# Residual layers: attention, gated feed-forward, chunked delta-rule recurrence and differential attention

A Trainium2 kernel in raw Bass, and a series of changes to it. Each change is traced through the code, then its result is given.

Each engine runs its own program, and semaphores alone order them; a `Counts` object per engine tracks the value that the next wait must ask for, inside dynamic loops too. The recurrence runs 16 steps, four head groups of four 64-token chunks: three groups in a loop, the fourth unrolled. Over the steps PE multiplies into the banks `AUX[0]` to `AUX[3]`, ACT copies out `XS`, `US` and the result into `BET`, DVE masks blocks and updates the state `S`, GpSimd widens operands, and SP refills `TBD`. Operand blocks in `RAWW` come in two sets chosen by `m = c % 2`; `y_done` tells that PE has finished a step, and `y_out` that ACT has emptied `AUX[2]`. A group norm over `BET` follows, with temporaries in `GNT`, which reuses the memory of the recurrence's buffers.

## The inputs

The reference program's inputs, by name, type and shape:

~~~text
x: float32 [1, 256, 2048]
pre_mix_g: float32 [1, 2048]
w_in: float32 [1, 2048, 4096]
rel_bias: float32 [1, 8, 257]
pool_w: float32 [1, 4, 256, 256]
pool_scale: float32 [1, 1024]
w_o: float32 [1, 2048, 2048]
post_mix_g: float32 [1, 2048]
pre_ffn_g: float32 [1, 2048]
w_up: float32 [1, 2048, 11264]
conv_w: float32 [1, 3, 11264]
conv_b: float32 [1, 11264]
w_down: float32 [1, 5632, 2048]
post_ffn_g: float32 [1, 2048]
a_mu_proj_2: float32 [1, 4, 2048]
a_mu_lora_2: float32 [1, 2, 2048]
a_w_in_2: float32 [1, 4, 2048, 2048]
a_w0_2: float32 [1, 2048]
a_w1_2: float32 [1, 2048, 96]
a_w2_2: float32 [1, 96, 2048]
a_a0_2: float32 [1, 2048]
a_a1_2: float32 [1, 2048, 96]
a_a2_2: float32 [1, 96, 2048]
a_k_k_2: float32 [1, 2048]
a_k_a_2: float32 [1, 2048]
a_r_k_2: float32 [1, 32, 64]
a_gn_g_2: float32 [1, 2048]
a_gn_b_2: float32 [1, 2048]
a_w_out_2: float32 [1, 2048, 2048]
w_k_shared_2: float32 [2048, 2048]
w_v_shared_2: float32 [2048, 2048]
b_w_qg_2: float32 [1, 2048, 4096]
b_lambda_2: float32 [1, 4, 128]
b_subln_g_2: float32 [1, 256]
b_w_out_2: float32 [1, 2048, 2048]
ln_g_2: float32 [2, 2048]
ln_b_2: float32 [2, 2048]
~~~

## The kernel

This version passes the check below. Parts that the changes do not touch are left out, as marked.

~~~python
import math
from contextlib import ExitStack
import numpy as np
import concourse.bass as bass
from concourse import mybir
F32 = mybir.dt.float32
F32R = mybir.dt.float32r
ALU = mybir.AluOpType
ACT = mybir.ActivationFunctionType
AX = mybir.AxisListType
ds = bass.ds
P = 128
T = 256
D = 2048
KD = D // P
FF = 5632
KF = FF // P
HALF = D // 2
HT = HALF // P
CHUNK = 64
NCH = T // CHUNK
POOL_WINDOWS = (2, 4, 8, 16)
NEG = -1e30
NORM_EPS = 1e-6
LN_EPS = 1e-5
GN_EPS = 64e-5
SUBLN_EPS = 1e-5
ALPHA = 4.0 ** 0.25
DECAY = -math.exp(-0.5)
LAM_INIT = 0.8 - 0.6 * math.exp(-0.3)
LORA = 96
HEAD_SCALE = 128.0 ** -0.5
PARAMS = [("pre_mix_g", KD), ("post_mix_g", KD), ("pre_ffn_g", KD), ("post_ffn_g", KD),
# ... lines 34 to 37 left out
COL = {}
# ... lines 39 to 42 left out
N_PARAM = _n
CONSTS = [("ident", P), ("ones", P), ("headones", P), ("stack", CHUNK), ("flip", P),
          ("band", 2 * T), ("dist", 2 * T), ("invcount", 4 * T), ("scan", T), ("tri", 2 * 2 * CHUNK)]
CCOL = {}
_n = 0
for _name, _cols in CONSTS:
    CCOL[_name] = _n
    _n += _cols
N_CONST = _n
def constants():
    c = np.zeros((P, N_CONST), np.float32)
    def put(name, a):
        c[:, CCOL[name]:CCOL[name] + a.shape[1]] = a
    p = np.arange(P)[:, None]
    t = np.arange(T)[None]
    put("ident", np.eye(P))
    put("ones", np.ones((P, P)))
    put("headones", (p // 64 == np.arange(P)[None] // 64))
    put("stack", (p % 64 == np.arange(64)[None]))
    put("flip", np.eye(P)[::-1])
    q = [p, p + P]
    seen = [(t // CHUNK) <= (x // CHUNK) for x in q]
    put("band", np.concatenate([np.where(s, 0.0, NEG) for s in seen], 1))
    put("dist", np.concatenate([np.where(s, np.abs(x - t), -100 * NEG) for s, x in zip(seen, q)], 1))
    put("invcount", np.concatenate([np.repeat(1.0 / np.minimum(t + 1, w), P, 0) for w in POOL_WINDOWS], 1))
    put("scan", np.repeat((t % CHUNK != 0), P, 0))
    h, s = p // 64, p % 64
    col = np.arange(2 * CHUNK)[None]
    same = (col // 64) == h
    tc = col[:, :64]
    put("tri", np.concatenate([same & (col % 64 > s), tc > s, tc >= s], 1))
    return c
KU = 4
UNIT_COLS = 256
RAW = 8
SPL = 4
class Counts:
    def __init__(self, eng):
        self.eng, self.n, self.reg = eng, {}, None
    def __call__(self, sem, k=1, what=""):
        key = (sem.name, what)
        self.n[key] = self.n.get(key, 0) + k
        if self.reg is None:
            return self.n[key]
        self.used.add(key)
        return self.n[key] + self.reg * self.per[key]
    def total(self, sem, what=""):
        return self.n[(sem.name, what)]
    def loop(self, iters, per):
        return _Loop(self, iters, {(s.name, "") if not isinstance(s, tuple) else (s[0].name, s[1]): k for s, k in per.items()})
class _Loop:
    def __init__(self, counts, iters, per):
        self.c, self.iters, self.per = counts, iters, per
    def __enter__(self):
        self.cm = self.c.eng.Fori(0, self.iters)
        i = self.cm.__enter__()
        self.c.reg, self.c.per, self.c.used = i, self.per, set()
        self.start = dict(self.c.n)
        return i
    def __exit__(self, *exc):
        if exc[0] is not None:
            return False
        c = self.c
        for key in c.used:
            did = c.n[key] - self.start.get(key, 0)
            assert did == self.per[key], (key, did, self.per[key])
            c.n[key] = self.start.get(key, 0) + self.per[key] * self.iters
        c.reg = None
        return self.cm.__exit__(*exc)
def program(nc, h):
    root = ExitStack()
    sems = {}
    def sem(name):
        sems[name] = root.enter_context(nc.semaphore(name))
        return sems[name]
    def sb(scope, name, shape, dt=F32):
        return scope.enter_context(nc.sbuf_tensor(name, shape, dt))
    def dram(name, shape):
        return nc.dram_tensor(name, shape, F32, kind="Internal").ap()
    with root:
        PV = sb(root, "params", [P, N_PARAM])
        NFIX = CCOL["flip"]
        CF = sb(root, "consts", [P, NFIX + 4 * CHUNK])
        IDENT, ONES, HEADONES = (CF[:, CCOL[n]:CCOL[n] + P] for n in ("ident", "ones", "headones"))
        TRI2 = CF[:, NFIX:NFIX + P]
        TRI_S = CF[:, NFIX + P:NFIX + P + CHUNK]
        TRI_I = CF[:, NFIX + P + CHUNK:]
        STACK = CF[:, CCOL["stack"]:CCOL["stack"] + CHUNK]
        RAWW = sb(root, "raw_w", [P, RAW, KU, UNIT_COLS])
        WHI = sb(root, "w_hi", [P, SPL, KU, UNIT_COLS], F32R)
        WLO = sb(root, "w_lo", [P, SPL, KU, UNIT_COLS], F32R)
        X = sb(root, "x", [P, KD, T])
        def norm_buffers(scope, tag, deep=2):
            return (sb(scope, "sq" + tag, [P, deep, 4, T]), sb(scope, "ht" + tag, [P, deep, 4, T]),
                    sb(scope, "ms" + tag, [P, T]), sb(scope, "rstd" + tag, [P, T]))
        with ExitStack() as s1:
            B1H, B1L = (sb(s1, n, [P, KD, T], F32R) for n in ("mix_hi", "mix_lo"))
            Z = sb(s1, "z", [P, 2 * KD, T])
# ... lines 141 to 143 left out
            with ExitStack() as s2:
                VTOK = sb(s2, "v_tok", [P, 8, 2, P])
                HANK = sb(s2, "bias_hankel", [P, 8, 384])
                FLIP = sb(s2, "flip", [P, P])
                BAND = sb(s2, "band", [P, 2, T])
                SS = sb(s2, "scores", [P, 2, 2, T])
                PT = sb(s2, "probs_t", [P, 2, 384])
                ST = sb(s2, "softmax_stats", [P, 2, 4])
                INVC = sb(s2, "invcount", [P, 4, T])
                PA = sb(s2, "pool_a", [P, HT, T])
                PB = sb(s2, "pool_b", [P, HT, T])
                POOLW = sb(s2, "pool_w", [P, 4, 2, 2 * P])
        with ExitStack() as s1:
            B2H, B2L = (sb(s1, n, [P, KD, T], F32R) for n in ("ff_hi", "ff_lo"))
            Y = sb(s1, "y", [P, KD, T])
            A2H, A2L = (sb(s1, n, [P, KD, T], F32R) for n in ("h2_hi", "h2_lo"))
            N2 = norm_buffers(s1, "_2")
            CV = sb(s1, "conv", [P, 4, T])
            GE = sb(s1, "gate", [P, 2, T])
            HG = sb(s1, "gated", [P, 2, T])
        with ExitStack() as s1:
            R, K, V = (sb(s1, n, [P, KD, T]) for n in ("r", "k", "v"))
# ... lines 166 to 169 left out
            with ExitStack() as s2:
                KAP, BET, BON = (sb(s2, n, [P, KD, T]) for n in ("kappa", "beta", "bonus"))
                with ExitStack() as s3:
                    W2S = sb(s3, "lora_2", [LORA, 2, D])
                    LOW = sb(s3, "lora_low", [LORA, 2, T])
                with ExitStack() as s3:
                    FMB = sb(s3, "beta_k_v_blocks", [P, 2, 3, 4, P])
                    XS, US, S = (sb(s3, n, [P, 4, CHUNK]) for n in ("wkv_x", "wkv_u", "wkv_s"))
                    SBD, UBD = (sb(s3, n, [P, 4, P]) for n in ("wkv_s_blocks", "wkv_u_blocks"))
                    OUTER = sb(s3, "outer", [P, 1024])
                    GCE = sb(s3, "chunk_decay", [P, KD, NCH])
                with ExitStack() as s3:
                    GNT = sb(s3, "group_norm_temps", [P, 4, 4, T])
# ... lines 183 to 187 left out
        with ExitStack() as s1:
            A5H, A5L = (sb(s1, n, [P, KD, T], F32R) for n in ("x_hi", "x_lo"))
            KS5, VS5, Q5, G5 = (sb(s1, n, [P, KD, T]) for n in ("k_shared", "v_shared", "q_diff", "silu_g_diff"))
            DIST = sb(s1, "distance", [P, 2, T])
# ... lines 192 to 194 left out
            LAM = sb(s1, "lambda", [P, 4])
# ... lines 196 to 201 left out
        def tmp(n, sz=1):
            return RAWW[:, n // 4, n % 4, :]
        ACC = [root.enter_context(nc.psum_tensor(f"acc{i}", [P, 512], F32)) for i in range(4)]
        AUX = [root.enter_context(nc.psum_tensor(f"aux{i}", [P, 512], F32)) for i in range(4)]
# ... lines 206 to 247 left out
        s_done, s_ready, sbd_ready, ubd_ready = sem("wkv_s_done"), sem("wkv_s_ready"), sem("s_blocks"), sem("u_blocks")
        y_done, y_out = sem("wkv_y_done"), sem("wkv_y_out")
        g_loaded = sem("silu_g_loaded")
        gn_sum, gn_centred, gn_sq = sem("gn_sum"), sem("gn_centred"), sem("gn_squares")
# ... lines 252 to 260 left out
        FIRST_TILES = 2 * KD + KD + 2 * KF + 3 * KD
        ALL_TILES = FIRST_TILES + 4 * KD
        def gnt(kind, f):
            return GNT[:, kind, f % 4, :]
# ... lines 265 to 267 left out
        GROUPS = [(0, 16), (16, 16), (32, 12)]
        STREAMS = [(3, A3H, A3L, V), (0, B3H, B3L, R), (1, A3H, A3L, K), (2, B3H, B3L, V)]
        W1S = RAWW[:, 0:3, :, :].rearrange("p a b c -> p (a b c)").rearrange("p (w k n) -> p w k n", w=2, k=KD)
        SCAN = tmp(30)
        lt_dram, t_dram, g_dram = dram("lt_scratch", (P, CHUNK, CHUNK)), dram("t_scratch", (P, CHUNK, CHUNK)), dram("g_scratch", (P, KD, T))
        LT = RAWW[:, 0:4, :, :].rearrange("p a b c -> p (a b c)").rearrange("p (s t) -> p s t", t=CHUNK)
        TT = RAWW[:, 4:8, :, :].rearrange("p a b c -> p (a b c)").rearrange("p (s t) -> p s t", t=CHUNK)
        def blocks(m, kind):
            return RAWW[:, 4 * m + kind // 2, 2 * (kind % 2):2 * (kind % 2) + 2, :].rearrange("p a c -> p (a c)")\
                .rearrange("p (i c) -> p i c", i=4)
        KBD, TBD, AKK, BT, KT, VBD = 0, 1, 2, 3, 4, 5
        def small(m, n):
            return RAWW[:, 4 * m + 3, n, :].rearrange("p (i c) -> p i c", i=4)
        ARK, ARB, VC = 0, 1, 2
        def diag(x):
            return x.unsqueeze(2).broadcast_to([P, 4, 2, CHUNK])
        MASK4 = HEADONES.rearrange("p (o h t) -> p o h t", o=1, h=2).broadcast_to([P, 4, 2, CHUNK])
        @block.sync
        def _(sp):
            seen = Counts(sp)
            def weights(iters, at, ku=KU, kt0=0, k0=0):
                with seen.loop(iters, {lo_made: RAW}) as i:
                    for b in range(2):
                        w, col = at(i, b)
                        wk = w.rearrange("(k p) n -> p k n", p=P)
                        for q in range(4):
                            u = 4 * b + q
                            sp.wait_ge(lo_made, seen(lo_made))
                            sp.dma_start(RAWW[:, u, 0:ku, :],
                                         wk[:, kt0 + q * ku:kt0 + (q + 1) * ku, ds(col, UNIT_COLS)])\
                              .then_inc(landed[u], 16)
            for dst, src in ((PV[:, :], h["params"]), (CF[:, 0:NFIX], h["consts"][:, 0:NFIX]),
                             (CF[:, NFIX:], h["consts"][:, CCOL["tri"]:]),
                             (X[:, :, :], h["x_t"].rearrange("(k p) t -> p k t", p=P))):
                sp.dma_start(dst, src).then_inc(loaded, 16)
            weights(8, lambda i, b: (w_in, i * 512 + b * 256))
            weights(4, lambda i, b: (h["w_o"][0], i * 512 + b * 256))
            for t0, tiles in GROUPS:
                weights(tiles // 2, lambda i, b: (w_up, i * 256 + (t0 * P + b * FF)))
                weights(4, lambda i, b: (w_down, i * 512 + b * 256), ku=tiles // 4, kt0=t0)
            for s_, *_ in STREAMS:
                weights(4, lambda i, b: (h["a_w_in_2"][0, s_], i * 512 + b * 256))
            sp.wait_ge(lo_made, seen.total(lo_made) + RAW)
            for w, n in enumerate(("a_w1_2", "a_a1_2")):
                sp.dma_start(W1S[:, w, :, :], h[n][0].rearrange("(k p) n -> p k n", p=P)).then_inc(lora_in, 16)
            sp.dma_start(SCAN, h["consts"][:, CCOL["scan"]:CCOL["scan"] + T]).then_inc(lora_in, 16)
            sp.wait_ge(acc_free, 4 + ALL_TILES)
            for w, n in enumerate(("a_w2_2", "a_a2_2")):
                sp.dma_start(W2S[:, w, :], h[n][0]).then_inc(lora_in, 16)
            for f in range(KD):
                sp.wait_ge(lt_ready, f + 1)
                for hh in range(2):
                    dst = lt_dram[8 * f:8 * f + 8].rearrange("(c h) s t -> h s c t", h=2)[hh]
                    sp.dma_start(dst, (XS, US)[f % 2][64 * hh:64 * hh + 64, :, :]).then_inc(lt_stored[f % 2], 16)
            for m in range(2):
                sp.wait_ge(lt_stored[m], 16 * KD)
            sp.wait_ge(tile_done, KD)
            sp.wait_ge(pool_done, KD)
            sp.dma_start(LT, lt_dram).then_inc(inv_in, 16)
            sp.wait_ge(inverted, 1)
            sp.dma_start(t_dram, TT).then_inc(t_stored, 16)
            sp.wait_ge(t_stored, 16)
            def load_t(g, c):
                m = c % 2
                src = t_dram.rearrange("(f c h) s t -> c h s f t", c=NCH, h=2)
                for hh in range(2):
                    sp.dma_start(blocks(m, TBD)[64 * hh:64 * hh + 64, :, 64 * hh:64 * hh + 64], src[c, hh, :, ds(4 * g, 4), :])\
                      .then_inc(t_loaded[m], 16)
            sp.wait_ge(t_zero, 1)
            load_t(0, 0)
            load_t(0, 1)
            with seen.loop(3, {y_done: 4}) as g:
                for c in range(NCH):
                    sp.wait_ge(y_done, seen(y_done))
                    load_t(g + (c + 2) // NCH, (c + 2) % NCH)
            for c in range(2):
                sp.wait_ge(y_done, seen(y_done))
                load_t(3, c + 2)
            sp.wait_ge(y_done, 4 * NCH)
            sp.dma_start(G4[:, :, :], g_dram).then_inc(g_loaded, 16)
            weights(4, lambda i, b: (h["a_w_out_2"][0], i * 512 + b * 256))
            for w in (h["w_k_shared_2"], h["w_v_shared_2"]):
                weights(4, lambda i, b: (w, i * 512 + b * 256))
            weights(8, lambda i, b: (h["b_w_qg_2"][0], i * 512 + b * 256))
            weights(4, lambda i, b: (h["b_w_out_2"][0], i * 512 + b * 256))
            out = h["out"].rearrange("(k p) t -> p k t", p=P)
            for q in range(4):
                sp.wait_ge(xn_ready, 4 + q + 1)
                sp.dma_start(out[:, 4 * q:4 * q + 4, :], X[:, 4 * q:4 * q + 4, :]).then_inc(stored, 16)
            sp.wait_ge(stored, 64)
        @block.gpsimd
        def _(pool):
            seen = Counts(pool)
            pool.sem_inc(lo_made, RAW)
            pool.sem_inc(unit_done, SPL)
            pool.sem_inc(acc_free, 4)
            pool.sem_inc(sq_free, 2)
            pool.sem_inc(sc_free, 2)
            pool.wait_ge(acc_free, 4 + 32)
            band0 = CCOL["band"]
            for dst, src in ((HANK[:, :, :], h["bias_rows"]),
                             (FLIP[:, :], h["consts"][:, CCOL["flip"]:CCOL["flip"] + P]),
                             (BAND[:, :, :], h["consts"][:, band0:band0 + 2 * T].rearrange("p (q t) -> p q t", q=2)),
                             (INVC[:, :, :], h["consts"][:, CCOL["invcount"]:CCOL["invcount"] + 4 * T].rearrange("p (g t) -> p g t", g=4)),
                             (POOLW[:, :, :, :], h["pool_w"][0].rearrange("g (c p) d -> p g c d", p=P))):
                pool.dma_start(dst, src).then_inc(side, 16)
            def link(ins):
                ins.then_inc(gstep, 1)
                pool.wait_ge(gstep, seen(gstep))
            U = Z[:, 3 * HT:4 * HT, :]
            src, dst, first = U, PA, 0
            for n, w in enumerate(POOL_WINDOWS):
                r = w // 2
                link(pool.tensor_tensor(dst[:, first:, r:], src[:, first:, r:], src[:, first:, 0:T - r], ALU.add))
                link(pool.tensor_copy(dst[:, first:, 0:r], src[:, first:, 0:r]))
                src, dst, first = dst, (PB if dst is PA else PA), first + 2
            pool.wait_ge(side, 5 * 16)
            for g in range(4):
                W = (PA, PB)[g % 2][:, 2 * g:2 * g + 2, :]
                link(pool.tensor_tensor(W, W, INVC[:, g:g + 1, :].broadcast_to([P, 2, T]), ALU.mult))
                pool.tensor_tensor(W, W, U[:, 2 * g:2 * g + 2, :], ALU.subtract).then_inc(pooled, 1)
            pool.wait_ge(acc_free, 4 + FIRST_TILES + 16)
            pool.dma_start(g_dram, V[:, :, :]).then_inc(g_stored, 16)
            def widen(dst, src):
                return pool.tensor_tensor(dst.rearrange("p i (h t) -> p i h t", h=2), diag(src), MASK4, ALU.mult)
            for s_ in range(KD + 2):
                if s_ < KD:
                    f, p = s_, s_ % 2
                    pool.wait_ge(l_ready, f + 1)
                    if f >= 2:
                        pool.wait_ge(tile_done, f - 1)
                    pool.tensor_tensor(tmp(14 + p), tmp(12 + p), KAP[:, f, :], ALU.subtract).then_inc(lp_ready, 1)
                    pool.tensor_tensor(tmp(24 + p), BON[:, f, :], BET[:, f, :], ALU.mult).then_inc(b1_ready, 1)
                if 1 <= s_ < KD + 1:
                    f, p = s_ - 1, (s_ - 1) % 2
                    pool.wait_ge(decays, f + 1)
                    pool.wait_ge(rk_ready, f + 1)
                    pool.tensor_copy(GCE[:, f, :], tmp(16 + p).rearrange("p (c t) -> p c t", c=NCH)[:, :, CHUNK - 1])
                    pool.tensor_tensor(R[:, f, :], R[:, f, :], tmp(16 + p), ALU.mult).then_inc(pool_done, 1)
                if s_ >= 2:
                    f, p = s_ - 2, s_ % 2
                    pool.wait_ge(tile_done, f + 1)
                    if f >= 2:
                        pool.wait_ge(lt_done, f - 1)
                    widen(FMB[:, p, 0, :, :], BET[:, f, :].rearrange("p (c t) -> p c t", c=NCH)).then_inc(blk_ready, 1)
            pool.wait_ge(tile_done, KD)
            pool.wait_ge(lt_done, KD)
# ... lines 415 to 434 left out
            with seen.loop(3, {tok_done: 4, x_done: 4}) as g:
                for c in range(NCH):
                    widen_step(g + (c + 2) // NCH, (c + 2) % NCH)
            for c in range(2):
                widen_step(3, c + 2)
# ... lines 440 to 450 left out
        def _(pe):
# ... lines 452 to 481 left out
            def quarters(sem_, per):
                base = seen(sem_, 4 * per) - 4 * per
                return [(sem_, base + per * (q + 1)) for q in range(4)]
            pe.wait_ge(loaded, 64)
            SQB = [N1[0]]
# ... lines 487 to 566 left out
            for s_ in range(KD + 2):
# ... lines 568 to 573 left out
                if s_ >= 2:
                    f = s_ - 2
                    pe.wait_ge(blk_ready, f + 1)
                    if f >= 2:
                        pe.wait_ge(lt_ready, f - 1)
                    for c in range(NCH):
                        mm = pe.matmul(ACC[f % 2][:, c * CHUNK:(c + 1) * CHUNK], FMB[:, f % 2, 0, c, :],
                                       KAP[:, f, c * CHUNK:(c + 1) * CHUNK], start=(c == 0), stop=(c == NCH - 1))
                    mm.then_inc(lt_done, 1)
            def pairs(g, c, first=False):
                m = c % 2
                fm = FMB[:, m, :, :, :]
                pe.wait_ge(fm_ready, seen(fm_ready))
                if not first:
                    pe.wait_ge(prep_out, seen(prep_out))
                for i in range(4):
                    sl = lambda x: x[:, ds(4 * g + i, 1), c * CHUNK:(c + 1) * CHUNK]
                    pe.matmul(ACC[0][:, i * P:i * P + CHUNK], fm[:, 1, i, :], sl(KAP), start=(i == 0), stop=False)
                    pe.matmul(ACC[0][:, i * P + CHUNK:(i + 1) * P], fm[:, 1, i, :], sl(R), start=False, stop=(i == 3))
                    pe.matmul(ACC[1][:, i * CHUNK:(i + 1) * CHUNK], fm[:, 0, i, :], sl(R), start=(i == 0), stop=False)
                    mm = pe.matmul(ACC[1][:, T + i * CHUNK:T + (i + 1) * CHUNK], fm[:, 2, i, :], STACK, start=False, stop=(i == 3))
                mm.then_inc(prep_done, 1)
            def turns(g, c, first=False):
                m = c % 2
                if not first:
                    pe.wait_ge(tok_out, seen(tok_out))
                for i in range(4):
                    pe.transpose(ACC[2][:, i * P:(i + 1) * P], FMB[:, m, 0, i, :], IDENT)
                    mm = pe.transpose(ACC[3][:, i * P:(i + 1) * P], FMB[:, m, 1, i, :], IDENT)
                mm.then_inc(tok_done, 1)
            def step(g, c, nxt):
                m = c % 2
                col = lambda bank, i: bank[:, i * CHUNK:(i + 1) * CHUNK]
                pe.wait_ge(prep_out, seen(prep_out, 1, "step"))
                pe.wait_ge(kap_ready, seen(kap_ready))
                for i in range(4):
                    mm = pe.matmul(col(AUX[0], i), blocks(m, AKK)[:, i, :], small(m, VC)[:, i, :], start=(i == 0), stop=(c == 0 and i == 3))
                if c > 0:
                    pe.wait_ge(s_ready, seen(s_ready))
                    for i in range(4):
                        mm = pe.matmul(col(AUX[0], i), blocks(m, KBD)[:, i, :], S[:, i, :], start=False, stop=(i == 3))
                mm.then_inc(x_done, 1)
                if nxt:
                    pairs(*nxt)
                pe.wait_ge(xs_ready, seen(xs_ready))
                pe.wait_ge(t_loaded[m], seen(t_loaded[m], 32))
                for i in range(4):
                    mm = pe.matmul(col(AUX[1], i), blocks(m, TBD)[:, i, :], XS[:, i, :], start=(i == 0), stop=(i == 3))
                mm.then_inc(u_done, 1)
                pe.wait_ge(tok_out, seen(tok_out, 1, "step"))
                if c < 3:
                    for i in range(4):
                        pe.matmul(col(AUX[3], i), blocks(m, KT)[:, i, :], small(m, VC)[:, i, :], start=(i == 0), stop=False)
                pe.wait_ge(y_out, seen(y_out))
                for i in range(4):
                    pe.matmul(col(AUX[2], i), blocks(m, VBD)[:, i, :], small(m, ARK)[:, i, :], start=(i == 0), stop=False)
                if c > 0:
                    pe.wait_ge(sbd_ready, seen(sbd_ready))
                    for i in range(4):
                        pe.matmul(col(AUX[2], i), SBD[:, i, :], R[:, ds(4 * g + i, 1), c * CHUNK:(c + 1) * CHUNK], start=False, stop=False)
                pe.wait_ge(us_ready, seen(us_ready))
                if c < 3:
                    for i in range(4):
                        mm = pe.matmul(col(AUX[3], i), blocks(m, BT)[:, i, :], US[:, i, :], start=False, stop=(i == 3))
                    mm.then_inc(s_done, 1)
                pe.wait_ge(ubd_ready, seen(ubd_ready))
                for i in range(4):
                    mm = pe.matmul(col(AUX[2], i), UBD[:, i, :], small(m, ARB)[:, i, :], start=False, stop=(i == 3))
                mm.then_inc(y_done, 1)
                if nxt:
                    turns(*nxt)
            pairs(0, 0, True)
            turns(0, 0, True)
            seen(y_out, -1)
            with seen.loop(3, {fm_ready: 4, prep_out: 4, (prep_out, "step"): 4, tok_out: 4, (tok_out, "step"): 4, kap_ready: 4,
                               s_ready: 3, xs_ready: 4, t_loaded[0]: 64, t_loaded[1]: 64, y_out: 4, sbd_ready: 3, us_ready: 4, ubd_ready: 4}) as g:
                for c in range(NCH):
                    step(g, c, (g + (c + 1) // NCH, (c + 1) % NCH))
            for c in range(NCH):
                step(3, c, (3, c + 1) if c < 3 else None)
            pe.wait_ge(y_out, 4 * NCH)
            for s_ in range(KD + 1):
                if s_ < KD:
                    if s_ >= 2:
                        pe.wait_ge(gn_centred, s_ - 1)
                    pe.matmul(AUX[s_ % 2][:, 0:T], HEADONES, BET[:, s_, :], start=True, stop=True).then_inc(gn_sum, 1)
                if s_ >= 1:
                    f = s_ - 1
                    pe.wait_ge(gn_sq, f + 1)
                    if f >= 2:
                        pe.wait_ge(gn_var, f - 1)
                    pe.matmul(AUX[2 + f % 2][:, 0:T], HEADONES, gnt(1, f), start=True, stop=True).then_inc(gn_sq_sum, 1)
            gemm(4, C4H, C4L, quarters(gn_ready, 4))
            def layer_sums(bufs):
                for q in range(4):
                    pe.wait_ge(xr_ready, seen(xr_ready))
                    for k in range(4):
                        mm = pe.matmul(AUX[1][:, 0:T], ONES, X[:, 4 * q + k, :], start=(q + k == 0), stop=(q + k == 6))
                mm.then_inc(ln_sum, 1)
                SQB[0] = bufs[0]
                square_sum()
            layer_sums(L4)
            gates = quarters(operand, 1)
            for n in range(4):
                gemm(4, A5H, A5L, gates)
            pe.wait_ge(acc_free, seen.total(acc_free) + 4)
            pe.wait_ge(lam_prod, 1)
            pe.matmul(AUX[0][:, 0:2], ONES, LAM[:, 0:2], start=True, stop=True).then_inc(lam_sum, 1)
            for n in range(8):
                if n >= 4:
                    pe.wait_ge(v5_tok, n - 3)
                for j in range(4):
                    mm = pe.transpose(ACC[n % 4][:, j * P:(j + 1) * P], VS5[:, 4 * (n % 4) + j, (n // 4) * P:(n // 4 + 1) * P], IDENT)
# ... lines 687 to 730 left out
        def _(act):
# ... lines 732 to 741 left out
                def out(i, j0):
                    act.wait_ge(unit_done, seen(unit_done, 4, "tile"))
                    seen(acc_free, 2, "tile")
                    evac(i, j0)
# ... lines 746 to 756 left out
                def rest():
                    out(iters - 1, 2)
                    if evac.last:
                        evac.last(iters)
# ... lines 761 to 764 left out
                def evac(i, j0):
                    for j in (j0, j0 + 1):
                        act.activation(dst[:, ds(4 * i + (tile0 + j), 1), :], ACC[j][:, 0:T].rearrange("p (o t) -> p o t", o=1), ACT.Copy, scale=scale)\
                           .then_inc(acc_free, 1)
# ... lines 769 to 776 left out
            def rsqrt(ms, rstd):
                act.wait_ge(var_ready, seen(var_ready))
                act.activation(rstd[:, :], ms[:, :], ACT.Sqrt).then_inc(rstd_ready, 1)
            def operand_hi(ht, hi):
                for j in range(4):
                    act.wait_ge(normed, seen(normed))
                    act.activation(hi[:, 4 * j:4 * j + 4, :], ht[:, j % 2, :, :], ACT.Copy).then_inc(nh_made, 1)
# ... lines 784 to 799 left out
            def turned_out(n):
                act.wait_ge(turned, seen(turned))
                if n >= 2:
                    act.wait_ge(pv_done, n - 1)
                act.activation(PT[:, n % 2, :], AUX[2 + n % 2][:, 0:384], ACT.Copy).then_inc(pt_ready, 1)
            def head_hi(n):
                act.wait_ge(pv_done, n + 1)
                act.activation(B1H[:, n, :], ACC[n % 2][:, 0:T], ACT.Copy).then_inc(pv_hi, 1)
# ... lines 808 to 827 left out
                def base(i, j):
                    col = 2 * i + (t0 + (j % 2) + KF * (j // 2))
                    act.activation(CV[:, j, :], ACC[j][:, 0:T], ACT.Identity,
                                   bias=PV[:, ds(col + cb, 1)], scale=PV[:, ds(col + (cw + 4 * KF), 1)]).then_inc(conv_base, 1)
                def split(i):
                    act.wait_ge(gated, seen(gated, 2))
                    act.activation(B2H[:, ds(2 * i, 2), :], HG[:, :, :], ACT.Copy).then_inc(gated_hi, 1)
# ... lines 835 to 849 left out
            def adder():
                def evac(i, j0):
                    pass
                evac.per, evac.last = {}, None
                return evac
# ... lines 855 to 863 left out
                def both(i, j0):
                    evac(i, j0)
                    if j0 == 0:
                        side(i)
                both.per, both.last = {**evac.per, **per}, evac.last
                return both
            def mixed_hi_part(hi):
                def side(i):
                    act.wait_ge(normed, seen(normed))
                    act.activation(hi[:, ds(4 * i, 4), :], HT3[:, :, :], ACT.Copy).then_inc(nh_made, 1)
                return side
            def silu_out(dst):
                def evac(i, j0):
                    for j in (j0, j0 + 1):
                        act.activation(dst[:, ds(4 * i + j, 1), :], ACC[j][:, 0:T].rearrange("p (o t) -> p o t", o=1), ACT.Silu)\
                           .then_inc(acc_free, 1)
# ... lines 880 to 908 left out
                if f >= 1:
                    act.wait_ge(kk_sum, f)
                    act.activation(tmp(16 + (f - 1) % 2), AUX[(f - 1) % 2][:, 0:T], ACT.Sqrt).then_inc(kk_norm, 1)
            for f in range(KD):
                p = f % 2
                act.wait_ge(l_ready, f + 1)
                if f >= 2:
                    act.wait_ge(tile_done, f - 1)
                    act.wait_ge(pool_done, f - 1)
                act.activation(tmp(16 + p), tmp(12 + p), ACT.Exp, scale=DECAY)
                act.activation(tmp(18 + p), tmp(12 + p), ACT.Exp, scale=-DECAY)
                act.wait_ge(lp_ready, f + 1)
                act.activation(tmp(20 + p), tmp(14 + p), ACT.Exp, scale=DECAY).then_inc(decays, 1)
            def tok_copy(g, c, first=False):
                m = c % 2
                act.wait_ge(tok_done, seen(tok_done))
                if not first:
                    act.wait_ge(y_done, seen(y_done, 1, "set"))
                act.activation(blocks(m, BT), ACC[2][:, :].rearrange("p (i c) -> p i c", i=4), ACT.Copy)
                act.activation(blocks(m, KT), ACC[3][:, :].rearrange("p (i c) -> p i c", i=4), ACT.Copy).then_inc(tok_out, 1)
            def step(g, c, nxt):
                w4 = lambda bank: bank[:, 0:T].rearrange("p (i c) -> p i c", i=4)
                act.wait_ge(x_done, seen(x_done))
                act.activation(XS[:, :, :], w4(AUX[0]), ACT.Copy).then_inc(xs_ready, 1)
                act.wait_ge(u_done, seen(u_done))
                act.activation(US[:, :, :], w4(AUX[1]), ACT.Copy).then_inc(us_ready, 1)
                act.wait_ge(y_done, seen(y_done))
                act.activation(BET[:, ds(4 * g, 4), c * CHUNK:(c + 1) * CHUNK], w4(AUX[2]), ACT.Copy).then_inc(y_out, 1)
                if nxt:
                    tok_copy(*nxt)
            act.wait_ge(t_stored, 16)
            tok_copy(0, 0, True)
            seen(y_done, -1, "set")
            with seen.loop(3, {tok_done: 4, (y_done, "set"): 4, x_done: 4, u_done: 4, y_done: 4}) as g:
                for c in range(NCH):
                    step(g, c, (g + (c + 1) // NCH, (c + 1) % NCH))
            for c in range(NCH):
                step(3, c, (3, c + 1) if c < 3 else None)
            for s_ in range(KD + 3):
                if s_ < KD:
                    act.wait_ge(gn_centred, s_ + 1)
                    act.activation(gnt(1, s_), gnt(0, s_), ACT.Square).then_inc(gn_sq, 1)
                if 1 <= s_ < KD + 1:
                    act.wait_ge(gn_var, s_)
                    act.activation(gnt(2, s_ - 1), gnt(2, s_ - 1), ACT.Sqrt).then_inc(gn_rstd, 1)
                if s_ >= 3:
                    f = s_ - 3
                    act.wait_ge(gn_gated, f + 1)
                    act.activation(C4H[:, f, :], gnt(3, f), ACT.Copy).then_inc(gn_hi, 1)
            gemm(4, copier(Y4))
            def layer_norm_part(bufs):
                squares(X, bufs[0], xc_ready)
                rsqrt(bufs[2], bufs[3])
            def split_x(hi):
                for q in range(4):
                    act.wait_ge(xn_ready, q + 1)
                    act.activation(hi[:, 4 * q:4 * q + 4, :], X[:, 4 * q:4 * q + 4, :], ACT.Copy).then_inc(nh_made, 1)
            layer_norm_part(L4)
            split_x(A5H)
            pend = gemm(4, copier(KS5), keep=True)
            pend = gemm(4, copier(VS5), pending=pend, keep=True)
            pend = gemm(4, copier(Q5, HEAD_SCALE), pending=pend, keep=True)
            gemm(4, silu_out(G5), pending=pend)
            act.wait_ge(lam_sum, 1)
            act.activation(LAM[:, 2:4], AUX[0][:, 0:2], ACT.Exp).then_inc(lam_exp, 1)
# ... lines 974 to 1012 left out
        def _(dve):
# ... lines 1014 to 1017 left out
            def link(ins):
                ins.then_inc(dstep, 1)
                dve.wait_ge(dstep, seen(dstep))
# ... lines 1021 to 1028 left out
                def out(i, j0):
                    seen(unit_done, 4, "tile")
                    seen(acc_free, 2, "tile")
                    evac(i, j0)
# ... lines 1033 to 1043 left out
                def rest():
                    out(iters - 1, 2)
                    if evac.last:
                        evac.last(iters)
# ... lines 1048 to 1050 left out
            def idle():
                def evac(i, j0):
                    pass
                evac.per, evac.last = {}, None
                return evac
            def variance(ms, eps=NORM_EPS):
                dve.wait_ge(sq_free, seen(sq_free, 4))
                link(dve.tensor_scalar(ms[:, :], AUX[0][:, 0:T], 1.0 / D, eps, ALU.mult, ALU.add))
                dve.reciprocal(ms[:, :], ms[:, :]).then_inc(var_ready, 1)
            def apply_norm(src, gain, ht, rstd, hi, lo):
                def low(j):
                    dve.wait_ge(nh_made, seen(nh_made))
                    dve.tensor_tensor(lo[:, 4 * j:4 * j + 4, :], ht[:, j % 2, :, :],
                                      hi[:, 4 * j:4 * j + 4, :].bitcast(F32), ALU.subtract).then_inc(operand, 1)
# ... lines 1065 to 1110 left out
            def head_lo(n):
                dve.wait_ge(pv_hi, seen(pv_hi))
                dve.tensor_tensor(B1L[:, n, :], ACC[n % 2][:, 0:T], B1H[:, n, :].bitcast(F32), ALU.subtract).then_inc(mix_ready, 1)
# ... lines 1114 to 1139 left out
                def low(i):
                    dve.wait_ge(gated_hi, seen(gated_hi))
                    dve.tensor_tensor(B2L[:, ds(2 * i, 2), :], HG[:, :, :], B2H[:, ds(2 * i, 2), :].bitcast(F32),
                                      ALU.subtract).then_inc(gated_ready, 2)
# ... lines 1144 to 1175 left out
            def shift_diff(i):
                x4 = X[:, ds(4 * i, 4), :]
                dve.tensor_tensor(XX3[:, :, 1:T], x4[:, :, 0:T - 1], x4[:, :, 1:T], ALU.subtract)
                link(dve.tensor_scalar(XX3[:, :, 0:1], x4[:, :, 0:1], -1.0, None, ALU.mult))
# ... lines 1180 to 1205 left out
                def evac(i, j0):
                    if j0 == 0:
                        if isinstance(i, int):
                            dve.wait_ge(unit_done, seen(unit_done, 0, "tile") - 4)
                        side(i)
# ... lines 1211 to 1239 left out
            for s_ in range(KD + 2):
# ... lines 1241 to 1258 left out
                if s_ >= 2:
                    f, p = s_ - 2, s_ % 2
                    dve.wait_ge(lt_done, f + 1)
                    if f >= 2:
                        dve.wait_ge(lt_stored[p], 32 * (f // 2))
                    dve.tensor_tensor((XS, US)[p][:, :, :], ACC[p][:, 0:T].rearrange("p (c t) -> p c t", c=NCH),
                                      TRI_S.unsqueeze(1).broadcast_to([P, NCH, CHUNK]), ALU.mult).then_inc(lt_ready, 1)
            dve.wait_ge(inv_in, 16)
            dve.wait_ge(inv_init, 1)
# ... lines 1268 to 1276 left out
            def pairs_out(g, c, first=False):
                m = c % 2
                dve.wait_ge(prep_done, seen(prep_done))
                if not first:
                    dve.wait_ge(y_done, seen(y_done))
                g0 = ACC[0][:, :].rearrange("p (i x t) -> p i x t", i=4, x=2)
                g1 = ACC[1][:, :].rearrange("p (x i t) -> p x i t", i=4, x=2)
                tri_i = TRI_I.unsqueeze(1).broadcast_to([P, 4, CHUNK])
                tri_2 = TRI2.rearrange("p (o h t) -> p o h t", o=1, h=2).broadcast_to([P, 4, 2, CHUNK])
                wide = lambda x: x.rearrange("p i (h t) -> p i h t", h=2)
                dve.tensor_tensor(wide(blocks(m, AKK)), diag(g0[:, :, 0, :]), tri_2, ALU.mult)
                dve.tensor_tensor(small(m, ARK), g0[:, :, 1, :], tri_i, ALU.mult)
                dve.tensor_tensor(small(m, ARB), g1[:, 0, :, :], tri_i, ALU.mult)
                dve.tensor_tensor(wide(blocks(m, VBD)), diag(g1[:, 1, :, :]), MASK4, ALU.mult)
                dve.tensor_copy(small(m, VC), g1[:, 1, :, :]).then_inc(prep_out, 1)
            def step(g, c, nxt):
                wide = lambda x: x[:, :, :].rearrange("p i (h t) -> p i h t", h=2)
                if nxt:
                    pairs_out(*nxt)
                dve.wait_ge(us_ready, seen(us_ready))
                dve.tensor_tensor(wide(UBD), diag(US[:, :, :]), MASK4, ALU.mult).then_inc(ubd_ready, 1)
                if c < 3:
                    dve.wait_ge(s_done, seen(s_done))
                    ps = AUX[3][:, 0:T].rearrange("p (i c) -> p i c", i=4)
                    if c > 0:
                        link(dve.tensor_tensor(S[:, :, :], ps, S[:, :, :], ALU.add))
                        ps = S[:, :, :]
                    dve.tensor_tensor(S[:, :, :], ps, GCE[:, ds(4 * g, 4), c:c + 1].broadcast_to([P, 4, CHUNK]), ALU.mult)\
                       .then_inc(s_ready, 1)
                    dve.wait_ge(s_ready, seen(s_ready))
                    dve.tensor_tensor(wide(SBD), diag(S[:, :, :]), MASK4, ALU.mult).then_inc(sbd_ready, 1)
            dve.wait_ge(t_stored, 16)
            pairs_out(0, 0, True)
            seen(y_done, -1)
            with seen.loop(3, {prep_done: 4, y_done: 4, us_ready: 4, s_done: 3, dstep: 2, s_ready: 3}) as g:
                for c in range(NCH):
                    step(g, c, (g + (c + 1) // NCH, (c + 1) % NCH))
            for c in range(NCH):
                step(3, c, (3, c + 1) if c < 3 else None)
            dve.wait_ge(y_out, 4 * NCH)
            for s_ in range(KD + 4):
                if s_ >= 4:
                    f = s_ - 4
                    dve.wait_ge(gn_hi, f + 1)
                    dve.tensor_tensor(C4L[:, f, :], gnt(3, f), C4H[:, f, :].bitcast(F32), ALU.subtract).then_inc(gn_ready, 1)
                if s_ < KD:
                    f = s_
                    dve.wait_ge(gn_sum, f + 1)
                    if f >= 4:
                        dve.wait_ge(gn_ready, f - 3)
                    dve.scalar_tensor_tensor(gnt(0, f), AUX[f % 2][:, 0:T], -1.0 / CHUNK, BET[:, f, :], ALU.mult, ALU.add)\
                       .then_inc(gn_centred, 1)
                if 1 <= s_ < KD + 1:
                    f = s_ - 1
                    dve.wait_ge(gn_sq_sum, f + 1)
                    link(dve.tensor_scalar(gnt(2, f), AUX[2 + f % 2][:, 0:T], 1.0 / CHUNK, GN_EPS, ALU.mult, ALU.add))
                    dve.reciprocal(gnt(2, f), gnt(2, f)).then_inc(gn_var, 1)
                if 2 <= s_ < KD + 2:
                    f = s_ - 2
                    gg, gb = COL["a_gn_g_2"] + f, COL["a_gn_b_2"] + f
                    dve.wait_ge(gn_rstd, f + 1)
                    link(dve.scalar_tensor_tensor(gnt(3, f), gnt(0, f), PV[:, gg:gg + 1], gnt(2, f), ALU.mult, ALU.mult))
                    dve.scalar_tensor_tensor(gnt(3, f), gnt(3, f), PV[:, gb:gb + 1], BON[:, f, :], ALU.add, ALU.add).then_inc(gn_out, 1)
            gemm(4, idle())
            def layer_norm(y, which, bufs, tiles, seen_operand):
                sq, mu, ms, rstd = bufs
                dve.wait_ge(acc_free, 4 + tiles)
                for q in range(4):
                    x4 = X[:, 4 * q:4 * q + 4, :]
                    dve.scalar_tensor_tensor(x4, x4, ALPHA, y[:, 4 * q:4 * q + 4, :], ALU.mult, ALU.add).then_inc(xr_ready, 1)
                dve.wait_ge(ln_sum, seen(ln_sum))
                wide = lambda v: v[:, :].unsqueeze(1).broadcast_to([P, 4, T])
# ... lines 1349 to 1425 left out
def kernel(**inputs):
# ... lines 1427 to 1438 left out
    h = {n: nc.dram_tensor("in_" + n, a.shape, F32, kind="ExternalInput").ap() for n, a in arrays.items()}
    h["out"] = nc.dram_tensor("out_t", (D, T), F32, kind="ExternalOutput").ap()
# ... lines 1441 to 1444 left out
~~~

## The check

Each version is built for the chip and then run in the instruction-level simulator with its race detector on. The run must end, and the outputs must be finite and agree with the reference within bounds. A version can fail by a data race (a PSUM bank conflict among them), a semaphore race, a deadlock, NaN or inf, wrong values, a read of memory that it has not written, or a refusal by the build. The simulator fills memory that was never written with NaN and refuses most reads of bytes that still belong to an earlier tile.

## Change 1, to the kernel above

~~~diff
--- before.py
+++ after.py
@@ -343,7 +343,7 @@
             for c in range(2):
                 sp.wait_ge(y_done, seen(y_done))
                 load_t(3, c + 2)
-            sp.wait_ge(y_done, 4 * NCH)
+            sp.wait_ge(y_done, 1 + 4 * NCH)
             sp.dma_start(G4[:, :, :], g_dram).then_inc(g_loaded, 16)
             weights(4, lambda i, b: (h["a_w_out_2"][0], i * 512 + b * 256))
             for w in (h["w_k_shared_2"], h["w_v_shared_2"]):
@@ -651,7 +651,7 @@
                     step(g, c, (g + (c + 1) // NCH, (c + 1) % NCH))
             for c in range(NCH):
                 step(3, c, (3, c + 1) if c < 3 else None)
-            pe.wait_ge(y_out, 4 * NCH)
+            pe.wait_ge(y_out, 1 + 4 * NCH)
             for s_ in range(KD + 1):
                 if s_ < KD:
                     if s_ >= 2:
@@ -1307,13 +1307,12 @@
                     dve.tensor_tensor(wide(SBD), diag(S[:, :, :]), MASK4, ALU.mult).then_inc(sbd_ready, 1)
             dve.wait_ge(t_stored, 16)
             pairs_out(0, 0, True)
-            seen(y_done, -1)
             with seen.loop(3, {prep_done: 4, y_done: 4, us_ready: 4, s_done: 3, dstep: 2, s_ready: 3}) as g:
                 for c in range(NCH):
                     step(g, c, (g + (c + 1) // NCH, (c + 1) % NCH))
             for c in range(NCH):
                 step(3, c, (3, c + 1) if c < 3 else None)
-            dve.wait_ge(y_out, 4 * NCH)
+            dve.wait_ge(y_out, 1 + 4 * NCH)
             for s_ in range(KD + 4):
                 if s_ >= 4:
                     f = s_ - 4
~~~

The change drops DVE's starting offset of -1 on `y_done` and raises the final waits on `y_done` in SP and on `y_out` in PE and DVE by one. Two things are to be checked: whether the `y_done` value awaited in `pairs_out` is reachable before DVE signals `ubd_ready`, and whether `y_done` and `y_out` ever reach `1 + 4 * NCH`.

DVE's `y_done` count is now 0 when the loop starts. Its first step begins with `pairs_out(*nxt)`, whose `dve.wait_ge(y_done, seen(y_done))` therefore asks for 1. PE gives that first increment on the `UBD` by `ARB` matmul of its first step, behind `pe.wait_ge(ubd_ready, seen(ubd_ready))`, which asks for 1. DVE builds `UBD` and signals `ubd_ready` only after `pairs_out` returns.

PE receives `xs_ready` and `us_ready` from ACT in that step and comes to the `ubd_ready` wait with the semaphore at 0. DVE stands at `y_done` of 1 with that semaphore at 0. Each needs a later signal of the other, and ACT, which also asks for `y_done` of 1, cannot help. The deadlock falls in the first chunk.

The final waits hold a second fault. PE runs 3 * 4 + 4 = 16 steps with one `y_done` each, and ACT makes 16 copies with one `y_out` each, while the new waits ask for 17. Those lines stand below the recurrence's steps, so the first circle is met first.

Verdict: it deadlocks.

Result: the version deadlocked.

~~~text
DeadlockException: Deadlock detected!
simulate(): machine quiescent with 43 timeline(s) still parked — deadlock:
  core 0 I-13527: parked on SemWait { wait: SyncWait { sync_type: semaphore, id: 192, ant_name: Some("wkv_y_done"), wait_mode: sem_ge_reg, wait_value: None, wait_reg: Some("DVE_tmp_13524") }, receive_overhead_ns: 7 }
  core 0 I-13528: parked on DeviceAcquire { device: Engine { engine: DVE, component: WAIT_STAGE }, role: OTHER, parts: DeviceParts { mask: 65535, mode: 0 } }
  core 0 I-13529: parked on DeviceAcquire { device: Engine { engine: DVE, component: WAIT_STAGE }, role: OTHER, parts: DeviceParts { mask: 65535, mode: 0 } }
  core 0 I-13530: parked on DeviceAcquire { device: Engine { engine: DVE, component: WAIT_STAGE }, role: OTHER, parts: DeviceParts { mask: 65535, mode: 0 } }
[cut]
~~~

## Change 2, to the kernel above

~~~diff
--- before.py
+++ after.py
@@ -334,6 +334,7 @@
                     sp.dma_start(blocks(m, TBD)[64 * hh:64 * hh + 64, :, 64 * hh:64 * hh + 64], src[c, hh, :, ds(4 * g, 4), :])\
                       .then_inc(t_loaded[m], 16)
             sp.wait_ge(t_zero, 1)
+            seen(y_done, 1)
             load_t(0, 0)
             load_t(0, 1)
             with seen.loop(3, {y_done: 4}) as g:
@@ -343,7 +344,7 @@
             for c in range(2):
                 sp.wait_ge(y_done, seen(y_done))
                 load_t(3, c + 2)
-            sp.wait_ge(y_done, 4 * NCH)
+            sp.wait_ge(y_done, 1 + 4 * NCH)
             sp.dma_start(G4[:, :, :], g_dram).then_inc(g_loaded, 16)
             weights(4, lambda i, b: (h["a_w_out_2"][0], i * 512 + b * 256))
             for w in (h["w_k_shared_2"], h["w_v_shared_2"]):
@@ -363,6 +364,8 @@
             pool.sem_inc(acc_free, 4)
             pool.sem_inc(sq_free, 2)
             pool.sem_inc(sc_free, 2)
+            pool.sem_inc(y_done, 1)
+            pool.sem_inc(y_out, 1)
             pool.wait_ge(acc_free, 4 + 32)
             band0 = CCOL["band"]
             for dst, src in ((HANK[:, :, :], h["bias_rows"]),
@@ -644,14 +647,13 @@
                     turns(*nxt)
             pairs(0, 0, True)
             turns(0, 0, True)
-            seen(y_out, -1)
             with seen.loop(3, {fm_ready: 4, prep_out: 4, (prep_out, "step"): 4, tok_out: 4, (tok_out, "step"): 4, kap_ready: 4,
                                s_ready: 3, xs_ready: 4, t_loaded[0]: 64, t_loaded[1]: 64, y_out: 4, sbd_ready: 3, us_ready: 4, ubd_ready: 4}) as g:
                 for c in range(NCH):
                     step(g, c, (g + (c + 1) // NCH, (c + 1) % NCH))
             for c in range(NCH):
                 step(3, c, (3, c + 1) if c < 3 else None)
-            pe.wait_ge(y_out, 4 * NCH)
+            pe.wait_ge(y_out, 1 + 4 * NCH)
             for s_ in range(KD + 1):
                 if s_ < KD:
                     if s_ >= 2:
@@ -1307,13 +1309,12 @@
                     dve.tensor_tensor(wide(SBD), diag(S[:, :, :]), MASK4, ALU.mult).then_inc(sbd_ready, 1)
             dve.wait_ge(t_stored, 16)
             pairs_out(0, 0, True)
-            seen(y_done, -1)
             with seen.loop(3, {prep_done: 4, y_done: 4, us_ready: 4, s_done: 3, dstep: 2, s_ready: 3}) as g:
                 for c in range(NCH):
                     step(g, c, (g + (c + 1) // NCH, (c + 1) % NCH))
             for c in range(NCH):
                 step(3, c, (3, c + 1) if c < 3 else None)
-            dve.wait_ge(y_out, 4 * NCH)
+            dve.wait_ge(y_out, 1 + 4 * NCH)
             for s_ in range(KD + 4):
                 if s_ >= 4:
                     f = s_ - 4
~~~

The change has GpSimd add one to `y_done` and `y_out` at the start and shifts the counts and final waits of SP, PE and DVE to match, leaving ACT's lines as printed. Two things are to be checked: whether ACT's `y_done` wait in `step` still follows PE's last matmul into `AUX[2]`, and whether SP's `load_t` still refills `TBD` only after its last reader.

ACT's plain `y_done` count starts at 0, so its first step asks for 1, and `pool.sem_inc(y_done, 1)` supplies that without PE. The last PE event that ACT has awaited there is `u_done`, on the fourth `TBD` matmul into `AUX[1]`. After it PE issues four `KT` matmuls into `AUX[3]`, passes its `y_out` wait of 1 on the credit, and issues four `VBD` by `ARK` matmuls into `AUX[2]`. ACT meanwhile copies `US` and then `w4(AUX[2])` into `BET`.

No wait orders that read after those writes. `AUX[2]` is one 2048-byte bank on all 128 partitions, and the Trainium skill's page "PSUM — Partial Sum Buffer" says that two engines in one bank and quadrant collide without arbitration. The copy can also miss the `UBD` product, since DVE builds `UBD` only from the finished `US`.

SP's count starts at 1, so after step k, counted from 0, it asks for k + 2, which is k + 1 finished PE steps. `load_t` then refills set k % 2, whose `TBD` step k read last. That place holds; the race is ACT's.

Verdict: it fails with a data race.

Result: the version failed with a data race.

~~~text
PsumBankConflict: PSUM bank conflict (core 0): Activation READ(aux2) and the earlier PE WRITE(aux2) both use PSUM bank 6, partitions 0-31, and nothing orders them: the earlier instruction is PE instruction #12096 and engine Activation is only synchronized with PE instructions through #12088. Two engines may not access one 2048-byte PSUM bank within the same 32-partition quadrant at the same time, reads included and whether or not their bytes overlap (here partitions 0-127 on PE and 0-127 on Activation): the bank is one single-ported RAM per partition and the hardware does not arbitrate. On trn2 the NEFF runs to completion and NRT reports TRAINIUM_NC_ERROR_TYPE_PSUM_COLLISION (NRT_EXEC_COMPLETED_WITH_ERR, code 1004), a colliding read can return corrupted data and a colliding Activation or DVE write is mostly dropped; measured for every pairing of a PE write, an Activation read or write and a DVE read or write in one block, clean across quadrants and across banks. Order the two with a semaphore wait, or put them on different banks. (neuron-cc's scheduler fences such pairs, in a pass concourse does not run; Tile serializes the accesses to each PSUM bank.)
[cut]
~~~

## Change 3, to the kernel above

~~~diff
--- before.py
+++ after.py
@@ -334,6 +334,7 @@
                     sp.dma_start(blocks(m, TBD)[64 * hh:64 * hh + 64, :, 64 * hh:64 * hh + 64], src[c, hh, :, ds(4 * g, 4), :])\
                       .then_inc(t_loaded[m], 16)
             sp.wait_ge(t_zero, 1)
+            seen(y_done, 1)
             load_t(0, 0)
             load_t(0, 1)
             with seen.loop(3, {y_done: 4}) as g:
@@ -343,7 +344,7 @@
             for c in range(2):
                 sp.wait_ge(y_done, seen(y_done))
                 load_t(3, c + 2)
-            sp.wait_ge(y_done, 4 * NCH)
+            sp.wait_ge(y_done, 1 + 4 * NCH)
             sp.dma_start(G4[:, :, :], g_dram).then_inc(g_loaded, 16)
             weights(4, lambda i, b: (h["a_w_out_2"][0], i * 512 + b * 256))
             for w in (h["w_k_shared_2"], h["w_v_shared_2"]):
@@ -363,6 +364,8 @@
             pool.sem_inc(acc_free, 4)
             pool.sem_inc(sq_free, 2)
             pool.sem_inc(sc_free, 2)
+            pool.sem_inc(y_done, 1)
+            pool.sem_inc(y_out, 1)
             pool.wait_ge(acc_free, 4 + 32)
             band0 = CCOL["band"]
             for dst, src in ((HANK[:, :, :], h["bias_rows"]),
@@ -644,14 +647,13 @@
                     turns(*nxt)
             pairs(0, 0, True)
             turns(0, 0, True)
-            seen(y_out, -1)
             with seen.loop(3, {fm_ready: 4, prep_out: 4, (prep_out, "step"): 4, tok_out: 4, (tok_out, "step"): 4, kap_ready: 4,
                                s_ready: 3, xs_ready: 4, t_loaded[0]: 64, t_loaded[1]: 64, y_out: 4, sbd_ready: 3, us_ready: 4, ubd_ready: 4}) as g:
                 for c in range(NCH):
                     step(g, c, (g + (c + 1) // NCH, (c + 1) % NCH))
             for c in range(NCH):
                 step(3, c, (3, c + 1) if c < 3 else None)
-            pe.wait_ge(y_out, 4 * NCH)
+            pe.wait_ge(y_out, 1 + 4 * NCH)
             for s_ in range(KD + 1):
                 if s_ < KD:
                     if s_ >= 2:
@@ -938,7 +940,7 @@
                     tok_copy(*nxt)
             act.wait_ge(t_stored, 16)
             tok_copy(0, 0, True)
-            seen(y_done, -1, "set")
+            seen(y_done, 1)
             with seen.loop(3, {tok_done: 4, (y_done, "set"): 4, x_done: 4, u_done: 4, y_done: 4}) as g:
                 for c in range(NCH):
                     step(g, c, (g + (c + 1) // NCH, (c + 1) % NCH))
@@ -1307,13 +1309,12 @@
                     dve.tensor_tensor(wide(SBD), diag(S[:, :, :]), MASK4, ALU.mult).then_inc(sbd_ready, 1)
             dve.wait_ge(t_stored, 16)
             pairs_out(0, 0, True)
-            seen(y_done, -1)
             with seen.loop(3, {prep_done: 4, y_done: 4, us_ready: 4, s_done: 3, dstep: 2, s_ready: 3}) as g:
                 for c in range(NCH):
                     step(g, c, (g + (c + 1) // NCH, (c + 1) % NCH))
             for c in range(NCH):
                 step(3, c, (3, c + 1) if c < 3 else None)
-            dve.wait_ge(y_out, 4 * NCH)
+            dve.wait_ge(y_out, 1 + 4 * NCH)
             for s_ in range(KD + 4):
                 if s_ >= 4:
                     f = s_ - 4
~~~

The change has GpSimd add one to `y_done` and `y_out` at the start and shifts the counts kept by SP, PE, ACT and DVE, and the final waits, accordingly. Two things are to be checked: whether every wait on `y_done`, including ACT's plain and "set" counts, names the same step as before, and whether PE's `y_out` wait still keeps `AUX[2]` until ACT has copied it.

Number the steps k = 0 to 15. `y_done` never exceeds one credit plus the PE steps finished, and its increment sits on a step's last matmul into `AUX[2]`; the Trainium skill's page "TensorE: Matmul & The Clock Gate" states that matmuls complete in program order. SP and ACT's plain count ask for k + 2, so k + 1 steps are finished: `TBD` of set k % 2 is free, and `AUX[2]` holds step k's full result. ACT's "set" count and DVE ask for k + 1, so k are finished, and the set they refill was last read in step k - 1.

Nothing stalls. In step 0 DVE's wait of 1 is met by the credit, so `UBD` gets built, and ACT's wait of 2 is met when PE ends that step. SP's last wait, 17, equals 1 + 16.

`y_out` is at most 1 plus ACT's copies. PE asks for k + 1 before step k's first matmul into `AUX[2]`, so all k earlier copies have ended. The last waits of 17 in PE and DVE stand for all 16 copies.

Verdict: it passes the check.

Result: the version passed the check.

## Change 4, on top of change 3

~~~diff
--- before.py
+++ after.py
@@ -1314,7 +1314,7 @@
                     step(g, c, (g + (c + 1) // NCH, (c + 1) % NCH))
             for c in range(NCH):
                 step(3, c, (3, c + 1) if c < 3 else None)
-            dve.wait_ge(y_out, 1 + 4 * NCH)
+            dve.wait_ge(y_out, 4 * NCH)
             for s_ in range(KD + 4):
                 if s_ >= 4:
                     f = s_ - 4
~~~

The change lowers DVE's wait on `y_out` before the group norm from `1 + 4 * NCH` to `4 * NCH`, with the initial credit on `y_out` kept. Two things are to be checked: whether `gn_sum` orders DVE's first read of `BET` after ACT's last copy into it, and whether DVE's first write to `GNT` follows every use of the earlier buffers in that memory.

PE keeps `pe.wait_ge(y_out, 1 + 4 * NCH)`, which is 17: one credit and 16 ACT copies. Only then does it issue the matmul of `HEADONES` with `BET[:, 0, :]` that carries `.then_inc(gn_sum, 1)`. DVE's own wait of 16 guarantees 15 copies, but at `s_` = 0 its next wait is `dve.wait_ge(gn_sum, f + 1)`, asking for 1. Its first read of `BET`, in the `scalar_tensor_tensor` below, therefore follows all 16 copies through PE.

That same instruction makes, with `gnt(0, 0)`, the first write to `GNT`, which lies over memory released by `FMB`, `XS`, `US`, `S` and `SBD`. The Trainium skill's page "TensorE: Matmul & The Clock Gate" gives PE's matmuls program order of completion, so `gn_sum` of 1 means every PE read of those buffers has ended. Their last writers had ended earlier, since PE awaited `fm_ready`, `xs_ready`, `us_ready`, `s_ready`, `sbd_ready` and `ubd_ready` in the steps. DVE's own reads of `US` and `S` ended with `ubd_ready` and `sbd_ready`. Both places are ordered by `gn_sum`.

Verdict: it passes the check.

Result: the version passed the check.

## Change 5, on top of change 3

~~~diff
--- before.py
+++ after.py
@@ -653,7 +653,7 @@
                     step(g, c, (g + (c + 1) // NCH, (c + 1) % NCH))
             for c in range(NCH):
                 step(3, c, (3, c + 1) if c < 3 else None)
-            pe.wait_ge(y_out, 1 + 4 * NCH)
+            pe.wait_ge(y_out, 4 * NCH)
             for s_ in range(KD + 1):
                 if s_ < KD:
                     if s_ >= 2:
~~~

The change lowers PE's wait on `y_out` before the group norm from `1 + 4 * NCH` to `4 * NCH`, with the initial credit on `y_out` kept. Two things are to be checked: whether PE reads the tiles of `BET` that ACT's last copy writes only after that copy, and whether PE's next matmul into `AUX[2]` follows ACT's last read of that bank.

`y_out` is at most one credit plus ACT's copies, so PE's wait of 16 leaves 15 copies finished. The one left open belongs to group 3, chunk 3: it writes `BET[:, 12:16, 192:256]`. PE's matmuls at `s_` = 0 and 1 read `BET[:, 0, :]` and `BET[:, 1, :]`, which the first four copies wrote. From `s_` = 2 on PE asks for `gn_centred` of `s_ - 1`, and DVE signals `gn_centred` only below its own `dve.wait_ge(y_out, 1 + 4 * NCH)`, that is 17 and all 16 copies. The read of `BET[:, 12, :]` stands behind `gn_centred` of 11.

PE's next matmul into `AUX[2]` comes at `s_` = 1 for f = 0, behind `pe.wait_ge(gn_sq, f + 1)`. ACT signals `gn_sq` after awaiting `gn_centred` of 1, which DVE gave after `y_out` reached 17, and the seventeenth count is the completion of ACT's last read of `AUX[2]`. The earlier matmuls go to `AUX[0]` and `AUX[1]`, other banks, whose last ACT reads PE awaited as `xs_ready` and `us_ready` in the sixteenth step.

Verdict: it passes the check.

Result: the version passed the check.
